# A change to a kernel

A Trainium2 kernel in raw Bass. Each change is traced through the code before it is run; then its result is given, and at the end why.

## The inputs

From the reference program:

~~~python
D_MODEL = 1024
BATCH = 1
SEQ = 256
DEPTH = 2
DEC_BATCH = 8
DEC_SEQ = 8
PAST_LEN = 1024
PAGE_SIZE = 128
N_EVEN = (DEPTH + 1) // 2
N_ODD = DEPTH // 2
ALPHA = (2.0 * DEPTH) ** 0.25
BETA = (8.0 * DEPTH) ** -0.25
D_FF = 2816
ROPE_BASE = 10000.0
MLA_HEADS = 8
MLA_Q_RANK = 256
MLA_KV_RANK = 128
MLA_NOPE = 64
MLA_ROPE = 32
MLA_V = 64
Q_BLOCK = 128
RET_HEADS = 4
RET_DK = 64
RET_DV = 128
RET_CHUNK = 64
GLA_HEADS = 4
GLA_DK = 64
GLA_DV = 128
GLA_GATE_RANK = 16
GLA_TAU = 16.0
GLA_CHUNK = 64
SSM_HEADS = 16
SSM_HEADDIM = 64
SSM_GROUPS = 2
SSM_DSTATE = 128
SSM_CONV = 4
SSM_CHUNK = 64
SSM_INNER = SSM_HEADS * SSM_HEADDIM
SSM_CONV_DIM = SSM_INNER + 2 * SSM_GROUPS * SSM_DSTATE
EVEN_SPLITS = (MLA_Q_RANK, MLA_KV_RANK, MLA_ROPE, RET_HEADS * RET_DK, RET_HEADS * RET_DK, RET_HEADS * RET_DV, RET_HEADS * RET_DV)
EVEN_IN = sum(EVEN_SPLITS)
EVEN_MIX = MLA_HEADS * MLA_V + RET_HEADS * RET_DV
ODD_IN = sum(ODD_SPLITS)
ODD_MIX = GLA_HEADS * GLA_DV + SSM_INNER
~~~

The reference program's inputs, by name, type and shape:

~~~text
x_prompt: float32 [1, 256, 1024]
x_sample: float32 [8, 8, 1024]
cache_mla_latent: float32 [1, 80, 128, 128]
cache_mla_krope: float32 [1, 80, 128, 32]
page_table: int32 [8, 8]
state_retention: float32 [1, 8, 4, 64, 128]
state_gla: float32 [1, 8, 4, 64, 128]
state_ssm: float32 [1, 8, 16, 128, 64]
state_conv: float32 [1, 8, 3, 1536]
c_prompt: float32 [1, 1024]
c_sample: float32 [8, 1024]
w_ada: float32 [2, 1024, 9216]
b_ada: float32 [2, 9216]
ln_g: float32 [2, 3, 1024]
ln_b: float32 [2, 3, 1024]
ffn_w1: float32 [2, 2, 1024, 2816]
ffn_w3: float32 [2, 2, 1024, 2816]
ffn_w2: float32 [2, 2, 2816, 1024]
w_in_even: float32 [1, 1024, 1952]
mla_q_norm: float32 [1, 256]
w_uq: float32 [1, 256, 768]
mla_kv_norm: float32 [1, 128]
w_uk: float32 [1, 128, 8, 64]
w_uv: float32 [1, 128, 8, 64]
ret_norm: float32 [1, 128]
w_out_even: float32 [1, 1024, 1024]
w_in_odd: float32 [1, 1024, 4128]
gla_w_gate: float32 [1, 16, 256]
gla_b_gate: float32 [1, 256]
gla_norm: float32 [1, 128]
ssm_conv_w: float32 [1, 4, 1536]
ssm_conv_b: float32 [1, 1536]
ssm_dt_bias: float32 [1, 16]
ssm_a_log: float32 [1, 16]
ssm_d: float32 [1, 16]
ssm_norm: float32 [1, 1024]
w_out_odd: float32 [1, 1536, 1024]
~~~

## The kernel

This version passes the check below. Parts that the changes do not touch are left out, as marked.

~~~python
from contextlib import ExitStack
import concourse.bass as bass
from concourse import mybir
import numpy as np
F32 = mybir.dt.float32
F32R = mybir.dt.float32r
U32 = mybir.dt.uint32
I32 = mybir.dt.int32
ALU = mybir.AluOpType
ACT = mybir.ActivationFunctionType
AX_X = mybir.AxisListType.X
P = 128
D = 1024
KD = D // P
TP, NSEQ, TS = 256, 8, 8
T = TP + NSEQ * TS
# ... lines 17 to 23 left out
RING = 3
# ... lines 25 to 31 left out
N_IN = {1: 4, 4: 8}
N_OUT = {1: 2, 4: 4}
MIXERS = (1, 4)
# ... lines 35 to 46 left out
PAST0 = BODY0[MIXERS[0]] + N_IN[MIXERS[0]]
# ... lines 48 to 52 left out
HM, RANK, NOPE, ROPE, VM = 8, 128, 64, 32, 64
QRANK = 256
HR, DKR, DVR = 4, 64, 128
PAGE, NPAGES = 128, 8
PAST = PAGE * NPAGES
ATT_SCALE = (NOPE + ROPE) ** -0.5
RMS_EPS = 1e-6
NTOK = 3
NS = NSEQ * TS
TOK = ((0, P), (P, P), (TP, NS))
GAMMA = 1.0 - np.exp2(-5.0 - np.arange(HR))
MASKED = -1e30
def packed(widths):
    at, out = 0, {}
    for name, width in widths:
        out[name] = (at, width)
        at += width
    return out, at
EVEN_CONSTS, N_EVEN_CONSTS = packed([
# ... lines 72 to 78 stand in the diff
    out = {}
    pos = np.concatenate([np.arange(TP), PAST + np.tile(np.arange(TS), NSEQ)]).astype(f)
    def rotary(width, copies):
        half = width // 2
        inv = (f(10000.0) ** (-np.arange(half, dtype=f) / f(half))).astype(f)
        ang = (pos[None, :] * inv[:, None]).astype(f)
        cos, sin = np.cos(ang).astype(f), np.sin(ang).astype(f)
        return np.tile(np.concatenate([cos, cos]), (copies, 1)), np.tile(np.concatenate([-sin, sin]), (copies, 1))
    out["cos_m"], out["sin_m"] = rotary(ROPE, P // ROPE)
    out["cos_r"], out["sin_r"] = rotary(DKR, P // DKR)
    i = np.arange(P)
    def swap(width):
        m = np.zeros((P, P), f)
        m[i, i // width * width + (i % width + width // 2) % width] = 1.0
        return m
    out["swap_m"], out["swap_r"] = swap(ROPE), swap(DKR)
    place = np.zeros((P, 2, P), f)
    place[i % ROPE, 0, i] = 1.0
    place[(i % ROPE + ROPE // 2) % ROPE, 1, i] = 1.0
# ... lines 98 to 109 stand in the diff
    decay_s = np.zeros((P, HR, NS))
    tail = np.zeros((P, NTOK, HR))
    lead = np.zeros((P, HR, TS))
    same = (col[:, None] // TS == col[None, :] // TS) & (col[:, None] <= col[None, :])
    for h in range(HR):
        g = GAMMA[h]
        diag = np.where(step >= 0, g ** np.maximum(step, 0), 0.0)
        decay_p[:, h, 0] = decay_p[:, h, 2] = diag
        decay_p[:, h, 1] = g ** (step + P)
        decay_s[:NS, h] = np.where(same, g ** np.maximum(col[None, :] - col[:, None], 0), 0.0)
        tail[:, 0, h], tail[:, 1, h] = g ** (TP - 1 - i), g ** (P - 1 - i)
        tail[:NS, 2, h] = g ** (TS - 1 - col % TS)
        lead[64 * (h % 2):64 * (h % 2) + 64, h] = g ** (1 + np.arange(TS))
    out["decay_p"], out["decay_s"] = decay_p.reshape(P, -1), decay_s.reshape(P, -1)
    out["tail"], out["lead"] = tail.reshape(P, -1), lead.reshape(P, -1)
    out["rows"] = (i[:, None] // ROPE == np.arange(4)[None, :])
# ... lines 126 to 134 left out
HALVES = (64, 32, 16, 8, 4, 2, 1, 0)
ODD_CONSTS, N_ODD_CONSTS = packed([
# ... lines 137 to 140 left out
def odd_constants():
    i = np.arange(P)
    out = {}
    restart = np.ones((P, T))
    restart[:, [0, P, *range(TP, T, TS)]] = 0.0
    out["restart"] = restart
    levels = np.zeros((P, len(HALVES), P))
    for n, half in enumerate(HALVES):
# ... lines 149 to 161 left out
def param_columns():
    at, out = 0, {}
    for name, width in (("ln_g", NBLK * KD), ("ln_b", NBLK * KD), ("b_ada", NBLK * 24), ("c", KD * NC)):
        out[name] = (at, width)
        at += width
# ... lines 167 to 169 left out
def build(nc, d):
    ctx = ExitStack()
    with ctx:
        def sb(name, shape, dt=F32):
            return ctx.enter_context(nc.sbuf_tensor(name, shape, dt))
        def sem(name):
            return ctx.enter_context(nc.semaphore(name))
        ring = sb("ring", [P, RING, SLOT])
        x = sb("x", [P, KD, T])
        y = sb("y", [P, KD, T])
        sq = sb("sq", [P, 3, T])
        ysum = sb("ysum", [P, T])
        sqsum = sb("sqsum", [P, T])
        mean2 = sb("mean2", [P, T])
        var = sb("var", [P, T])
        rstd = sb("rstd", [P, T])
        silu_g = sb("silu_g", [P, 2, T])
        gated = sb("gated", [P, 3, NSEQ, TS])
        cols, n_params = param_columns()
        params = sb("params", [P, n_params])
        sc = sb("sc", [P, KD, 32])
        ada_raw = sb("ada_raw", [P, 2, 512])
        add_turn = sb("add_turn", [P, WIDE])
        ada = sb("ada", [P, 24, NC])
        modA = sb("modA", [P, KD, NC])
        modB = sb("modB", [P, KD, NC])
        gate = sb("gate", [P, KD, NC])
        ones_d = sb("ones_d", [P, P])
        eps_rms = sb("eps_rms", [P, 1])
        ident = sb("ident", [P, P])
# ... lines 200 to 205 stand in the diff
        def param(name, *shape):
            at, width = cols[name]
            v = params[:, at:at + width]
            return v.rearrange("p (a b) -> p a b", b=shape[-1]) if shape else v
        ln_g, ln_b = param("ln_g", KD), param("ln_b", KD)
        b_ada, cT = param("b_ada", 24), param("c", NC)
        hidden = arena[:, 0:KF * T].rearrange("p (f t) -> p f t", t=T)
        h_lo = sb("h_lo", [P, KD, T], F32R)
        hidden_lo = sb("hidden_lo", [P, KF, T], F32R)
        hidden_hi = sb("hidden_hi", [P, KF, T], F32R)
        w_hi = sb("w_hi", [P, 2, UNIT], F32R)
        w_lo = sb("w_lo", [P, 2, UNIT], F32R)
        h_hi = sb("h_hi", [P, KD, T], F32R)
        assert 2 * KF * T + 4 * UNIT + KD * T <= ARENA
        taken = [0]
        def lay(*shape, at=None, of=None):
            n = int(np.prod(shape))
            start = taken[0] if at is None else at
            if at is None:
                taken[0] += n
                assert taken[0] <= ARENA, taken
            v = (arena if of is None else of)[:, start:start + n]
            names = "abcd"[:len(shape)]
            if len(shape) == 1:
                return v
            return v.rearrange(f"p ({' '.join(names)}) -> p {' '.join(names)}", **dict(zip(names[1:], shape[1:])))
# ... lines 232 to 236 left out
        rq = lay(2, T)
        rk = lay(2, T)
        vn = lay(NTOK, HR * DVR)
        sgr = lay(HR, T)
        qn = lay(HM // 2, T)
        kr_rot = lay(T)
        q_ls = lay(NSEQ, HM * TS, at=0)
# ... lines 244 to 252 stand in the diff
        mix = lay(KD, T)
        lat = lay(T)
# ... lines 255 to 260 stand in the diff
        vmask = lay(NSEQ, DVR, of=h_flat, at=0)
        ro = lay(HR, T, of=h_flat, at=NSEQ * DVR)
        state_p = lay(HR // 2, DVR, of=h_flat, at=NSEQ * DVR + HR * T)
        q_lat = lay(HM, T, of=y_flat, at=0)
        o_lat = lay(HM, T, of=h_flat, at=0)
        ro_sq = [sq[:, 0, :], sq[:, 1, :], sq[:, 2, :], mean2[:]]
        ro_r = [silu_g[:, 0, :], silu_g[:, 1, :], var[:], rstd[:]]
        def even(name, *shape):
            at, width = EVEN_CONSTS[name]
            v = even_c[:, at:at + width]
            return v.rearrange("p (a b) -> p a b", b=shape[-1]) if shape else v
        w_uq, w_uk, w_uv = even("w_uq", HM * (NOPE + ROPE)), even("w_uk", RANK), even("w_uv")
        decay_p, decay_s = even("decay_p", 3 * P), even("decay_s", NS)
        place, mask_s, tail_c, lead_c = even("place", P), even("mask_s", NS), even("tail", HR), even("lead", TS)
# ... lines 275 to 278 left out
        gv = lay(NTOK, HR * DVR)
# ... lines 280 to 285 left out
        gktail = lay(NTOK, HR * DKR)
        st1 = lay(HR // 2, DVR)
        st2 = lay(HR // 2, DVR)
        gla_end = taken[0]
        assert gla_end >= KF * T
        odd_c = lay(N_ODD_CONSTS)
        state_g = lay(NSEQ, HR // 2, DVR)
# ... lines 293 to 297 left out
        dtx, dt, dtu, dts, dtp, ua = (lay(NTOK, HS) for _ in range(6))
# ... lines 299 to 319 left out
        def odd(name, *shape):
            at, width = ODD_CONSTS[name]
# ... lines 322 to 336 left out
        w_done = sem("w_done")
# ... lines 338 to 369 left out
        def ev(name):
            if name not in named:
                named[name] = sem(name)
            return named[name]
        def rows64(h):
            return slice(64 * (h % 2), 64 * (h % 2) + 64)
        dve_chain = sem("dve_chain")
# ... lines 377 to 392 left out
        def wait_landed(pe, n, i=0):
            past = len([m for m in range(PAST0, min(n + 1, PAST0 + NSEQ)) if m % RING == n % RING])
            pe.wait_ge(landed[n % RING], 16 * (n // RING + 1 + past * (NPAGES - 1)) + i * 16)
# ... lines 396 to 405 left out
        def past_of(b):
            return ring[:, (PAST0 + b) % RING, 0:NPAGES * 3 * PAGE].rearrange("p (j n) -> p j n", n=3 * PAGE)
        block = ctx.enter_context(nc.Block())
        @block.sync
        def _(sp):
            sp.dma_start(params[:], d["params"]).then_inc(s_load, 16)
            sp.dma_start(add_turn[:], d["add_turn"]).then_inc(s_load, 16)
            def stream(n0, src, first, count):
                width = src.shape[2]
                def one(s, i):
                    n = n0 + s
                    if n >= RING:
                        sp.wait_ge(w_done, n - RING + 1 + i * RING)
# ... lines 419 to 421 left out
            def load_past():
                for b in range(NSEQ):
                    n = PAST0 + b
                    sp.wait_ge(w_done, n - RING + 1)
# ... lines 426 to 431 left out
            for i in range(NBLK):
# ... lines 433 to 452 left out
                if i == 0:
                    sp.dma_start(ident[:], d["ident"]).then_inc(ev("even_landed"), 16)
# ... lines 455 to 461 left out
        def _(pe):
# ... lines 463 to 469 left out
            def conditioning(i):
                n0 = ADA0[i]
                for s in range(N_ADA):
# ... lines 473 to 480 left out
                    last.then_inc(w_done, 1)
# ... lines 482 to 484 left out
            def ffn(i):
# ... lines 486 to 492 left out
                def up(s, it):
                    for j in range(2):
# ... lines 495 to 505 left out
                        last.then_inc(unit_first if j == 0 else w_done, 1)
                slots(pe, N_UP, up)
                def down(s, it):
                    if d0 + s >= RING:
                        pe.wait_ge(y_done, d0 + s - RING + 1 + it * RING)
                    for j in range(2):
# ... lines 512 to 519 left out
                        last.then_inc(unit_first if j == 0 else w_done, 1)
# ... lines 521 to 529 left out
            def project(i, slot, banks, groups, halfway=None):
# ... lines 531 to 533 left out
                for g, (bank, what) in enumerate(zip(banks, groups)):
                    if g == 2 and halfway:
                        halfway()
                    for k in range(KD):
# ... lines 538 to 541 left out
                        else:
                            t0, size = TOK[what]
                            last = nc.tensor.matmul(ps[bank][0:size, :], h[:, k, t0:t0 + size], w[:, k, :],
                                                    start=(k == 0), stop=(k == KD - 1))
                last.then_inc(w_done, 1)
            def out_project(i, tiles, depth, parts):
                for k in range(KD):
# ... lines 549 to 557 left out
                    last.then_inc(w_done if k % tiles == tiles - 1 else out_tile, 1)
            def tiles_of(n):
                return [slice(m * P, (m + 1) * P) for m in range(n)]
            def group(out, pairs):
                for k, (lhs, rhs) in enumerate(pairs):
                    last = nc.tensor.matmul(out, lhs, rhs, start=(k == 0), stop=(k == len(pairs) - 1))
                return last
            def even_mixer(i):
# ... lines 566 to 599 left out
                for a in range(HM):
                    if a >= 4:
                        pe.wait_ge(ev("q_lat_copied"), a - 3)
                    group(ps[2 + a % 4][:, 0:T], [(w_uk[rows64(a), a // 2, :], qn[rows64(a), a // 2, :])])\
# ... lines 604 to 606 left out
                def prompt_scores(a):
# ... lines 608 to 610 left out
                    for tb in range(2):
                        keys = slice(0, P * (tb + 1))
                        q = slice(tb * P, (tb + 1) * P)
                        last = group(bank[:, tb * P:tb * P + P * (tb + 1)],
                                     [(q_lat[:, a, q], lat[:, keys]), (qr[:, a // 4, q], kr4[:, a % 4, keys])])
                    last.then_inc(ev("prompt_scores"), 1)
                def prompt_values(a):
# ... lines 618 to 620 left out
                    for m in range(3):
                        last = nc.tensor.transpose(ps[4 + a % 2][:, m * P:(m + 1) * P],
                                                   prob[:, a % 2, m * P:(m + 1) * P], ident[:])
# ... lines 624 to 629 left out
                    pt = [prob_t[:, a % 2, m * P:(m + 1) * P] for m in range(3)]
                    group(bank[:, 0:P], [(lat_n[:, 0, :], pt[0])])
                    group(bank[:, P:2 * P], [(lat_n[:, 0, :], pt[1]), (lat_n[:, 1, :], pt[2])])\
                        .then_inc(ev("prompt_o"), 1)
                prompt_scores(0)
                for a in range(HM):
                    if a + 1 < HM:
                        prompt_scores(a + 1)
# ... lines 638 to 669 stand in the diff
                pe.wait_ge(ev("values_copied"), 1)
                out_project(i, KD // N_OUT[i], KD, mix)
            def retention_like(q, k, name):
                pe.wait_ge(ev("rotated_r"), 1)
                for t, (t0, size) in enumerate(TOK):
                    for m in range(2):
                        last = nc.tensor.transpose(ps[1 + t][0:size, m * P:(m + 1) * P], k[:, m, t0:t0 + size], ident[:])
                last.then_inc(ev("ret_k_turned"), 1)
                pe.wait_ge(ev("rotated_m"), 1)
                def head_scores(a):
                    if a >= 2:
                        pe.wait_ge(ev("ret_decayed"), a - 1)
                    r, m, bank = rows64(a), a // 2, ps[4 + a % 2]
# ... lines 683 to 685 left out
                def head_values(a):
# ... lines 687 to 689 left out
                    r, m, bank = rows64(a), a // 2, ps[6 + a % 2]
                    s, v = scores[:, a % 2, :], slice(a * DVR, (a + 1) * DVR)
# ... lines 692 to 705 left out
                for a in range(HR):
                    v = slice(a * DVR, (a + 1) * DVR)
# ... lines 708 to 725 left out
            def odd_mixer(i):
# ... lines 727 to 803 left out
                pe.wait_ge(ev("xs_copied"), NTOK)
# ... lines 805 to 842 left out
                pe.wait_ge(ev("tail_ready"), NTOK)
# ... lines 844 to 877 left out
        def _(act):
# ... lines 879 to 883 left out
            def copy_raw(i, s):
                act.wait_ge(w_done, ADA0[i] + s + 1)
# ... lines 886 to 888 left out
            def modulate(i):
                src = y if i else x
# ... lines 891 to 893 left out
                for k in range(KD):
                    nc.scalar.activation(h[:, k, 0:TP], src[:, k, 0:TP], ACT.Identity, bias=modB[:, k, 0:1],
                                         scale=modA[:, k, 0:1]).then_inc(mod_prompt, 1)
                    if i not in MIXERS:
                        nc.scalar.activation(h_hi[:, k, 0:TP], src[:, k, 0:TP], ACT.Identity, bias=modB[:, k, 0:1],
                                             scale=modA[:, k, 0:1]).then_inc(h_hi_done, 1)
            def round_unit(i, up, s, j, it=0):
# ... lines 901 to 903 left out
                if before >= 2:
                    if j == 0:
                        act.wait_ge(unit_first, before // 2 + it * RING)
                    else:
                        act.wait_ge(w_done, n + it * RING)
# ... lines 909 to 915 left out
            def ffn(i):
                n0, f0 = BODY0[i], KF * ffn_index(i)
                def silu(s, j, it):
                    if j == 0:
                        act.wait_ge(unit_first, N_FFN * ffn_index(i) + s + 1 + it * RING)
                    else:
                        act.wait_ge(w_done, n0 + s + 1 + it * RING)
# ... lines 923 to 957 left out
            def norm(i):
# ... lines 959 to 964 left out
                nc.scalar.activation(rstd[:], rstd[:], ACT.Exp, scale=-0.5).then_inc(rstd_done, 1)
# ... lines 966 to 968 left out
            def copy(out, bank, scale=1.0):
                return nc.scalar.activation(out, bank, ACT.Copy, scale=scale)
            def even_mixer(i):
                n = BODY0[i]
                act.wait_ge(w_done, n + 1)
# ... lines 974 to 976 left out
                copy(kr[0:ROPE, :], ps[5][0:ROPE, 0:T]).then_inc(ev("even_in"), 1)
                act.wait_ge(w_done, n + 2)
# ... lines 979 to 981 left out
                copy(rk[:, 1, :], ps[3][:, 0:T], DKR ** -0.5).then_inc(ev("even_in"), 1)
                act.wait_ge(w_done, n + 3)
# ... lines 984 to 986 left out
                act.wait_ge(w_done, n + 4)
# ... lines 988 to 995 left out
                nc.scalar.activation(rstd[:], rstd[:], ACT.Exp, scale=-0.5).then_inc(ev("latent_r"), 1)
                act.wait_ge(ev("queries"), 1)
                for m, bank in enumerate((2, 4, 5, 6)):
                    copy(qn[:, m, :], ps[bank][:, 0:T])
                copy(qr[:, 0, :], ps[7][:, 0:T])
                copy(qr[:, 1, :], ps[0][:, 0:T]).then_inc(ev("queries_copied"), 1)
                for a in range(HR):
                    act.wait_ge(ev("ret_o"), a + 1)
                    copy(ro[:, a, :], ps[6 + a % 2][:, 0:T])
                    nc.scalar.activation(ro_sq[a], ps[6 + a % 2][:, 0:T], ACT.Square).then_inc(ev("ret_o_copied"), 1)
                act.wait_ge(ev("ret_ms"), 1)
                for a in range(HR):
                    last = nc.scalar.activation(ro_r[a], ps[1 + a][:, 0:T], ACT.Ln, bias=eps_rms[:], scale=D / DVR)
                chain(last)
                for a in range(HR):
                    last = nc.scalar.activation(ro_r[a], ro_r[a], ACT.Exp, scale=-0.5)
# ... lines 1012 to 1015 left out
                copy(lat_n[:, 0:2, :], ps[1][:, 0:2 * P].rearrange("p (a n) -> p a n", n=P))
                copy(lat_n[0:NS, 2, :], ps[1][0:NS, 2 * P:3 * P]).then_inc(ev("lat_copied"), 1)
                for a in range(HM):
                    act.wait_ge(ev("q_lat_made"), a + 1)
                    copy(q_lat[:, a, :], ps[2 + a % 4][:, 0:T]).then_inc(ev("q_lat_copied"), 1)
                def prompt_exp(a):
                    act.wait_ge(ev("prompt_max"), a + 1)
                    pr, u = prob[:, a % 2, :], a % 2
                    nc.scalar.activation(pr[:, 0:P], pr[:, 0:P], ACT.Exp, bias=stat[:, u, 0:1],
                                         accum_out=stat[:, 2 + u, 0:1])
                    nc.scalar.activation(pr[:, P:3 * P], pr[:, P:3 * P], ACT.Exp, bias=stat[:, u, 1:2],
                                         accum_out=stat[:, 2 + u, 1:2]).then_inc(ev("prompt_exp"), 1)
                prompt_exp(0)
                act.wait_ge(ev("ret_p_stored"), 16)
                for a in range(HM):
                    if a + 1 < HM:
                        prompt_exp(a + 1)
                    act.wait_ge(ev("prompt_turned"), a + 1)
# ... lines 1034 to 1056 stand in the diff
                last.then_inc(ev("values_copied"), 1)
                act.dma_start(d["out_lat"], lat[:]).then_inc(ev("even_stored"), 16)
                act.wait_ge(ev("rotated_m"), 1)
                act.dma_start(d["out_krope"], kr_rot[0:ROPE, :]).then_inc(ev("even_stored"), 16)
                act.wait_ge(ev("ret_state_new"), HR)
                act.dma_start(d["out_ret_s"], state_r[:]).then_inc(ev("even_stored"), 16)
                for k in range(KD):
                    square(i, k, 0)
            def odd_mixer(i):
                n = BODY0[i]
                def arrived(slot):
                    act.wait_ge(w_done, n + slot + 1)
                arrived(0)
                for m in range(2):
                    copy(gq[:, m, :], ps[BANKS_IN[m]][:, 0:T], DKR ** -0.5)
                for m in range(2):
                    last = copy(gk[:, m, :], ps[BANKS_IN[2 + m]][:, 0:T])
                last.then_inc(ev("odd_in"), 1)
                arrived(1)
                for t, (_, size) in enumerate(TOK):
                    last = copy(gv[0:size, t, :], ps[(6, 7, 0)[t]][0:size, :])
                last.then_inc(ev("odd_in"), 1)
                arrived(2)
                for m, bank in enumerate((3, 1, 2, 4)):
# ... lines 1081 to 1084 left out
                copy(dtx[:, 0:2, :], ps[6][:, 0:2 * HS].rearrange("p (a b) -> p a b", b=HS))
                copy(dtx[0:NS, 2, :], ps[6][0:NS, 2 * HS:3 * HS])
                copy(glr[0:GATE_RANK, :], ps[5][0:GATE_RANK, 0:T]).then_inc(ev("small_copied"), 1)
                act.wait_ge(ev("gate_made"), 1)
                act.wait_ge(xnew_done, KD * i)
                for m, bank in enumerate((7, 0)):
                    last = nc.scalar.activation(gla[:, m, :], ps[bank][:, 0:T], ACT.Identity,
                                                bias=odd("b_gate")[:, m:m + 1])
# ... lines 1093 to 1095 left out
                nc.scalar.activation(ge[:], ge[:], ACT.Ln, bias=1.0).then_inc(ev("gate_log"), 1)
# ... lines 1097 to 1099 left out
                nc.scalar.activation(dtu[:], dtu[:], ACT.Exp, scale=-1.0).then_inc(ev("dt_exp"), 1)
# ... lines 1101 to 1124 left out
                nc.scalar.activation(ge[:], ge[:], ACT.Exp, scale=1.0 / TAU).then_inc(ev("gla_exps"), 1)
# ... lines 1126 to 1148 left out
                def conv_first(f):
                    if f >= 2:
                        act.wait_ge(ev("conv_done"), f - 1)
                    nc.scalar.activation(acc[f % 2], xpad[:, f, 0:CONV_OUT], ACT.Identity,
                                         bias=odd("conv_b")[:, f:f + 1], scale=conv_w[:, 0, f:f + 1])\
# ... lines 1154 to 1166 left out
                for t, (_, size) in enumerate(TOK):
                    act.wait_ge(ev("xs_turned"), t + 1)
                    copy(bn[0:size, t, :], ps[4][0:size, 0:GROUPS * DSTATE]).then_inc(ev("bn_copied"), 1)
                for t, (_, size) in enumerate(TOK):
# ... lines 1171 to 1178 left out
                    if t:
                        for q in range(HS // heads):
                            k = HS // heads + q
                            act.wait_ge(ev("decay_made"), DECAYS[t] + k + 1)
                            nc.scalar.activation(sized(c_exp, t)[:, q * heads:(q + 1) * heads, :],
                                                 ps[5 + k % 2][:].rearrange("p (a n) -> p a n", n=size), ACT.Exp,
                                                 scale=float(D)).then_inc(ev("decay_copied"), 1)
# ... lines 1186 to 1190 left out
                    nc.scalar.activation(dec_p[:], ps[0][:, HS:2 * HS], ACT.Exp, scale=float(D)).then_inc(ev("tails"), 1)
# ... lines 1192 to 1233 left out
        def _(pool):
# ... lines 1235 to 1238 left out
            for i in range(NBLK):
                if i == MIXERS[0]:
                    pool.wait_ge(ev("even_in"), 3)
                    pool.wait_ge(w_done, BODY0[i] + N_IN[i])
# ... lines 1243 to 1250 left out
                if i == MIXERS[1]:
                    pool.wait_ge(ev("odd_in"), 2)
                    pool.wait_ge(w_done, BODY0[i] + N_IN[i])
# ... lines 1254 to 1265 left out
                for k in range(KD):
# ... lines 1267 to 1269 left out
                    nc.gpsimd.tensor_tensor(ysum[:], ysum[:], y[:, k, :], ALU.add).then_inc(sumy_done, 1)
# ... lines 1271 to 1273 left out
                    nc.gpsimd.tensor_tensor(sqsum[:], sqsum[:], sq[:, k % RING, :], ALU.add).then_inc(sumq_done, 1)
                for k in range(KD):
                    pool.wait_ge(xhat_done, KD * i + k + 1)
                    nc.gpsimd.tensor_scalar(x[:, k, :], y[:, k, :], ln_g[:, i, k:k + 1], ln_b[:, i, k:k + 1],
                                            ALU.mult, ALU.add).then_inc(xnew_done, 1)
        @block.vector
        def _(dve):
            links = [0]
            def link(ins):
                links[0] += 1
                ins.then_inc(dve_chain, 1)
                dve.wait_ge(dve_chain, links[0])
            def prepare(i):
# ... lines 1287 to 1289 left out
                shift, scale, gt = ada[:, 0:KD, :], ada[:, KD:2 * KD, :], ada[:, 2 * KD:3 * KD, :]
# ... lines 1291 to 1302 left out
                src = y if i else x
# ... lines 1304 to 1322 left out
            def residual(i, s, it):
# ... lines 1324 to 1333 left out
                nc.vector.tensor_tensor(samples(yt), gated[:, s % RING], samples(xt), ALU.add).then_inc(y_done, 1)
            def ffn(i):
# ... lines 1336 to 1355 left out
                def down(s, it):
                    for j in range(2):
                        if s == 0:
                            multiply(N_UP - 1, j, 0)
                        elif j:
                            dve.wait_ge(w_done, n0 + N_UP + s + it * RING)
# ... lines 1362 to 1368 left out
                dve.wait_ge(w_done, n0 + N_FFN)
                residual(i, N_DOWN - 1, 0)
            def norm(i):
                mean, msq = ps[BANK_MEAN][:, 0:T], ps[BANK_MSQ][:, 0:T]
                dve.wait_ge(mean2_done, i + 1)
                nc.vector.scalar_tensor_tensor(out=var[:], in0=msq, scalar=LN_EPS, in1=mean2[:],
                                               op0=ALU.add, op1=ALU.subtract).then_inc(var_done, 1)
# ... lines 1376 to 1390 left out
            def even_mixer(i):
# ... lines 1392 to 1425 left out
                for a in range(HR):
# ... lines 1427 to 1430 left out
                    nc.vector.tensor_tensor(scores[0:NS, a % 2, 3 * P:], ps[4 + a % 2][0:NS, 3 * P:3 * P + NS],
                                            decay_s[0:NS, a, :], ALU.mult).then_inc(ev("ret_decayed"), 1)
# ... lines 1433 to 1435 left out
                for a in range(HR):
                    dve.wait_ge(ev("ret_state_add"), a + 1)
                    for half in range(2):
                        st = state_r[rows64(a), 4 * half:4 * half + 4, a // 2, :]
                        last = nc.vector.scalar_tensor_tensor(
                            out=st, in0=st, scalar=float(GAMMA[a] ** TS),
                            in1=ps[5 + half][rows64(a), :].rearrange("p (b n) -> p b n", n=DVR),
                            op0=ALU.mult, op1=ALU.add)
# ... lines 1444 to 1449 left out
                def prompt_max(a):
# ... lines 1451 to 1454 left out
                    nc.vector.scalar_tensor_tensor(out=pr, in0=ps[2 + a % 2][:, 0:3 * P], scalar=ATT_SCALE,
                                                   in1=even("mask_p"), op0=ALU.mult, op1=ALU.add)\
                      .then_inc(ev("prompt_masked"), 1)
                    dve.wait_ge(ev("prompt_masked"), a + 1)
                    nc.vector.tensor_reduce(stat[:, u, 0:1], pr[:, 0:P], AX_X, ALU.max)
                    link(nc.vector.tensor_reduce(stat[:, u, 1:2], pr[:, P:3 * P], AX_X, ALU.max))
                    nc.vector.tensor_scalar(stat[:, u, :], stat[:, u, :], -1.0, None, ALU.mult)\
                      .then_inc(ev("prompt_max"), 1)
                def prompt_norm(a):
                    dve.wait_ge(ev("prompt_exp"), a + 1)
                    pr, u = prob[:, a % 2, :], a % 2
                    link(nc.vector.reciprocal(stat[:, 2 + u, :], stat[:, 2 + u, :]))
                    nc.vector.tensor_scalar(pr[:, 0:P], pr[:, 0:P], stat[:, 2 + u, 0:1], None, ALU.mult)
                    nc.vector.tensor_scalar(pr[:, P:3 * P], pr[:, P:3 * P], stat[:, 2 + u, 1:2], None, ALU.mult)\
                      .then_inc(ev("prompt_norm"), 1)
                prompt_max(0)
                for a in range(HM):
                    if a + 1 < HM:
                        prompt_max(a + 1)
                    prompt_norm(a)
                dve.wait_ge(ev("q_lat_copied"), HM)
# ... lines 1476 to 1500 stand in the diff
                nc.vector.memset(dtx[:], 0.0).then_inc(ev("dt_clear"), 1)
                nc.vector.memset(xpad[:, :, 0:CONV - 1], 0.0)
                nc.vector.tensor_copy(xpad[:, :, WP:].rearrange("p f (b t) -> p f b t", t=WS)[:, :, :, 0:CONV - 1], hist[:])
                nc.vector.memset(s_pair[:], 0.0)
                link(nc.vector.memset(s_samp[:], 0.0))
                dve.wait_ge(ev("small_copied"), 1)
                nc.vector.tensor_tensor(dtx[:], dtx[:], odd("dt_bias").unsqueeze(1).to_broadcast([P, NTOK, HS]), ALU.add)\
                  .then_inc(ev("dt_biased"), 1)
                dve.wait_ge(ev("dt_exp"), 1)
                link(nc.vector.tensor_scalar(dts[:], dtu[:], 2.0, None, ALU.add))
                link(nc.vector.reciprocal(dts[:], dts[:]))
# ... lines 1512 to 1514 left out
                for k in (13, 11, 9, 7, 5, 3):
                    link(nc.vector.scalar_tensor_tensor(out=dtp[:], in0=dtp[:], scalar=1.0 / k, in1=dtu[:],
                                                        op0=ALU.add, op1=ALU.mult))
                link(nc.vector.scalar_tensor_tensor(out=dtp[:], in0=dtp[:], scalar=1.0, in1=dts[:],
                                                    op0=ALU.add, op1=ALU.mult))
                link(nc.vector.tensor_scalar(dtx[:], dtx[:], 0.0, None, ALU.max))
                link(nc.vector.scalar_tensor_tensor(out=dt[:], in0=dtp[:], scalar=2.0, in1=dtx[:],
                                                    op0=ALU.mult, op1=ALU.add))
                link(nc.vector.scalar_tensor_tensor(out=ua[:], in0=dt[:], scalar=-1.0,
                                                    in1=e_a[:].unsqueeze(1).to_broadcast([P, NTOK, HS]),
# ... lines 1525 to 1528 left out
                for m in range(2):
                    last = nc.vector.tensor_tensor_scan(seg[:, m, :], odd("restart"), gla[:, m, :], 0.0, ALU.mult, ALU.add)
                link(last)
                def level_diff(k):
                    half = HALVES[k]
                    w = TP if half >= TS else T
                    v = seg[:, :, 0:w].rearrange("p m (n l) -> p m n l", l=2 * half)
                    nc.vector.tensor_tensor(ge[:, :, 0:w].rearrange("p m (n l) -> p m n l", l=2 * half), v,
                                            v[:, :, :, half - 1:half].to_broadcast([P, 2, w // (2 * half), 2 * half]),
# ... lines 1538 to 1579 left out
                nc.vector.tensor_copy(st1[:].rearrange("p a n -> p (a n)"), ps[0][:, 0:2 * DVR]).then_inc(ev("gla_state1"), 1)
# ... lines 1581 to 1588 left out
                for a in range(HR):
                    dve.wait_ge(ev("gla_state_add"), a + 1)
                    for half in range(2):
                        st = state_g[rows64(a), 4 * half:4 * half + 4, a // 2, :]
# ... lines 1593 to 1676 left out
                for b in range(NSEQ):
                    dve.wait_ge(ev("ssm_add_s"), b + 1)
                    st = ssm[:, b % 2, :]
# ... lines 1680 to 1686 left out
                dve.wait_ge(ev("y_kept"), NTOK)
# ... lines 1688 to 1698 left out
            def out_residual(i):
                tiles = KD // N_OUT[i]
                dve.wait_ge(xnew_done, KD * i)
                for k in range(KD):
                    if k % tiles == tiles - 1:
                        dve.wait_ge(w_done, OUT0[i] + k // tiles + 1)
# ... lines 1705 to 1719 left out
def kernel(**inputs):
# ... lines 1721 to 1761 left out
    lat = a["cache_mla_latent"][0]
# ... lines 1763 to 1814 left out
~~~

## The check

Each version is built for the chip and then run in the instruction-level simulator with its race detector on. The run must end, and the outputs must be finite and agree with the reference within bounds. A version can fail by a data race, a semaphore race, a deadlock, NaN or inf, wrong values, a read of memory that it has not written, or a refusal by the build. The simulator fills memory that was never written with NaN and refuses most reads of bytes that still belong to an earlier tile.

## Change 1, to the kernel above

~~~diff
--- before.py
+++ after.py
@@ -72,7 +72,7 @@
     ("w_uq", 2 * HM * (NOPE + ROPE)), ("w_uk", HM // 2 * RANK), ("w_uv", HM * VM),
     ("q_norm", 2), ("kv_norm", 1), ("ret_norm", 1),
     ("cos_m", T), ("sin_m", T), ("cos_r", T), ("sin_r", T), ("swap_m", P), ("swap_r", P), ("place", 2 * P),
-    ("mask_p", 3 * P), ("mask_s", NSEQ // 2 * NS), ("decay_p", HR * 3 * P), ("decay_s", HR * NS),
+    ("mask_p", 3 * P), ("mask_s", NSEQ * NS), ("decay_p", HR * 3 * P), ("decay_s", HR * NS),
     ("tail", NTOK * HR), ("lead", HR * TS), ("rows", 4)])
 def even_constants():
     f = np.float32
@@ -98,12 +98,11 @@
     out["place"] = place.reshape(P, -1)
     later = np.where(i[None, :] > i[:, None], f(MASKED), f(0))
     out["mask_p"] = np.concatenate([later, np.zeros((P, P), f), later], 1)
-    row_seq, row_t = i // 64, i % TS
+    row_t = i % TS
     col = np.arange(NS)
-    mask_s = np.full((P, NSEQ // 2, NS), MASKED, f)
-    for p in range(NSEQ // 2):
-        seen = (col[None, :] // TS == 2 * p + row_seq[:, None]) & (col[None, :] % TS <= row_t[:, None])
-        mask_s[:, p][seen] = 0.0
+    mask_s = np.full((P, NSEQ, NS), MASKED, f)
+    for b in range(NSEQ):
+        mask_s[:, b][(col[None, :] // TS == b) & (col[None, :] % TS <= row_t[:, None])] = 0.0
     out["mask_s"] = mask_s.reshape(P, -1)
     step = i[None, :] - i[:, None]
     decay_p = np.zeros((P, HR, 3, P))
@@ -200,6 +199,7 @@
         sample_of = sb("sample_of", [P, NSEQ])
         pages = sb("pages", [1, NSEQ * NPAGES], I32)
         stat = sb("stat", [P, 4, 2])
+        stat_s = sb("stat_s", [P, 2, 8])
         with nc.sbuf_tensor("h", [P, KD, T], F32) as h, nc.sbuf_tensor("arena", [P, ARENA], F32) as arena:
             pass
         ps = [ctx.enter_context(nc.psum_tensor(f"ps{b}", [P, 512], F32)) for b in range(8)]
@@ -244,9 +244,7 @@
         q_rs = lay(NSEQ, HM * TS, at=NSEQ * HM * TS)
         prob = lay(2, 3 * P, at=4 * T)
         prob_t = lay(2, 3 * P, at=4 * T + 6 * P)
-        prob_s = lay(PAST + NS, at=4 * T + 12 * P)
-        prob_st = lay(NPAGES + 1, P, at=4 * T + 12 * P + PAST + NS)
-        assert 12 * P + PAST + NS + (NPAGES + 1) * P <= (2 + 2 + 4) * T + NTOK * HR * DVR
+        assert 12 * P <= (2 + 2 + 4) * T + NTOK * HR * DVR
         taken[0] = KF * T
         even_c = lay(N_EVEN_CONSTS)
         state_r = lay(NSEQ, HR // 2, DVR)
@@ -255,6 +253,9 @@
         qr = lay(2, T)
         kr4 = lay(4, T)
         lat_n = lay(NTOK, RANK)
+        prob_s = lay(2, PAST + NS)
+        inverse = lay(2, P)
+        prob_st = lay(NPAGES + 2, NS)
         ktail = lay(NTOK, HR * DKR, of=y_flat, at=0)
         scores = lay(2, 3 * P + NS, of=y_flat, at=NTOK * HR * DKR)
         q_lead = lay(HR, NS, of=y_flat, at=NTOK * HR * DKR + 2 * (3 * P + NS))
@@ -638,32 +639,39 @@
                     prompt_values(a)
                 pe.wait_ge(ev("prompt_o_copied"), HM)
                 pe.wait_ge(ev("sample_q"), 1)
-                def sample_scores(p, b):
-                    wait_landed(pe, PAST0 + 2 * p + b)
-                    ql, qro, past = q_ls[:, 2 * p + b, :], q_rs[0:64, 2 * p + b, :], past_of(2 * p + b)
+                pe.wait_ge(ev("turned_clear"), 1)
+                def sample_scores(b):
+                    if b >= 2:
+                        pe.wait_ge(ev("sample_exp"), b - 1)
+                    wait_landed(pe, PAST0 + b)
+                    u = b % 2
+                    ql, qro, past = q_ls[:, b, :], q_rs[0:64, b, :], past_of(b)
                     for half in range(2):
                         pg = slice(4 * half, 4 * half + 4)
-                        group(ps[2 + half][rows64(b), :], [(ql, past[:, pg, 0:PAGE]),
-                                                           (qro, past[0:64, pg, 2 * PAGE:3 * PAGE])])
-                    return group(ps[4][rows64(b), 0:NS], [(ql, lat[:, TP:T]), (qro, kr4[0:64, 0, TP:T])])
-                sample_scores(0, 0)
-                for p in range(NSEQ // 2):
-                    sample_scores(p, 1).then_inc(ev("sample_scores"), 1)
-                    if p + 1 < NSEQ // 2:
-                        pe.wait_ge(ev("sample_masked"), p + 1)
-                        sample_scores(p + 1, 0)
-                    pe.wait_ge(ev("sample_norm"), p + 1)
+                        group(ps[2 + 2 * u + half][0:NS, :], [(ql, past[:, pg, 0:PAGE]),
+                                                              (qro, past[0:64, pg, 2 * PAGE:3 * PAGE])])
+                    group(ps[1 + 6 * u][0:NS, 0:NS], [(ql, lat[:, TP:T]), (qro, kr4[0:64, 0, TP:T])])\
+                        .then_inc(ev("sample_scores"), 1)
+                for b in range(2):
+                    sample_scores(b)
+                for b in range(NSEQ):
+                    pe.wait_ge(ev("sample_inverse"), b + 1)
+                    u = b % 2
                     for j in range(NPAGES):
-                        nc.tensor.transpose(ps[5 + j // 4][:, (j % 4) * P:(j % 4 + 1) * P],
-                                            prob_s[:, j * P:(j + 1) * P], ident[:])
-                    nc.tensor.transpose(ps[7][0:NS, 0:P], prob_s[:, PAST:PAST + NS], ident[:])\
-                      .then_inc(ev("sample_turned"), 1)
-                    pe.wait_ge(ev("sample_turned_copied"), p + 1)
-                    for b in range(2):
-                        q, past = rows64(b), past_of(2 * p + b)
-                        group(ps[0][:, q], [(past[:, j, PAGE:2 * PAGE], prob_st[:, j, q]) for j in range(NPAGES)]
-                              + [(lat_n[0:NS, 2, :], prob_st[0:NS, NPAGES, q])]).then_inc(w_done, 1)
-                pe.wait_ge(ev("sample_o_copied"), NSEQ // 2)
+                        width = P if j < NPAGES - 1 else NS
+                        nc.tensor.matmul(ps[6][:, j * NS:j * NS + width], prob_s[0:NS, u, j * P:(j + 1) * P],
+                                         inverse[0:NS, u, 0:width], start=True, stop=True)
+                    if b:
+                        pe.wait_ge(ev("sample_o_copied"), b)
+                    nc.tensor.matmul(ps[0][0:NS, P:2 * P], prob_s[0:NS, u, PAST:PAST + NS], inverse[0:NS, u, :],
+                                     start=True, stop=True).then_inc(ev("sample_turned"), 1)
+                    pe.wait_ge(ev("sample_turned_copied"), b + 1)
+                    past, flat = past_of(b), prob_st[:].rearrange("p j n -> p (j n)")
+                    group(ps[0][:, 0:P], [(past[:, j, PAGE:2 * PAGE], flat[:, j * NS:j * NS + P]) for j in range(NPAGES)]
+                          + [(lat_n[0:NS, 2, :], flat[0:NS, NPAGES * NS:NPAGES * NS + P])]).then_inc(w_done, 1)
+                    if b + 2 < NSEQ:
+                        sample_scores(b + 2)
+                pe.wait_ge(ev("sample_o_copied"), NSEQ)
                 for a in range(HM):
                     last = group(ps[1 + a // 2][rows64(a), 0:T], [(w_uv[:, a * VM:(a + 1) * VM], o_lat[:, a, :])])
                 last.then_inc(ev("values"), 1)
@@ -1034,23 +1042,26 @@
                     copy(prob_t[:, a % 2, :], ps[4 + a % 2][:, 0:3 * P]).then_inc(ev("prompt_turned_copied"), 1)
                     act.wait_ge(ev("prompt_o"), a + 1)
                     copy(o_lat[:, a, 0:TP], ps[6 + a % 2][:, 0:TP]).then_inc(ev("prompt_o_copied"), 1)
-                for p in range(NSEQ // 2):
-                    act.wait_ge(ev("sample_scores"), p + 1)
-                    copy(prob_s[:, 0:512], ps[2][:], ATT_SCALE)
-                    copy(prob_s[:, 512:1024], ps[3][:], ATT_SCALE).then_inc(ev("sample_copied"), 1)
-                    act.wait_ge(ev("sample_max"), p + 1)
-                    nc.scalar.activation(prob_s[:], prob_s[:], ACT.Exp, bias=stat[:, 0, 0:1],
-                                         accum_out=stat[:, 2, 0:1]).then_inc(ev("sample_exp"), 1)
-                    act.wait_ge(ev("sample_turned"), p + 1)
-                    copy(prob_st[:, 0:4, :], ps[5][:].rearrange("p (a n) -> p a n", n=P))
-                    copy(prob_st[:, 4:8, :], ps[6][:].rearrange("p (a n) -> p a n", n=P))
-                    copy(prob_st[0:NS, 8, :], ps[7][0:NS, 0:P]).then_inc(ev("sample_turned_copied"), 1)
-                    act.wait_ge(w_done, PAST0 + 2 * p + 2)
-                    for b in range(2):
-                        t0 = TP + (2 * p + b) * TS
-                        last = copy(o_lat[:, :, t0:t0 + TS],
-                                    ps[0][:, rows64(b)].rearrange("p (a t) -> p a t", t=TS))
-                    last.then_inc(ev("sample_o_copied"), 1)
+                def sample_exp(b):
+                    act.wait_ge(ev("sample_max"), b + 1)
+                    u = b % 2
+                    for m, src in enumerate((ps[2 + 2 * u][0:NS, :], ps[3 + 2 * u][0:NS, :], prob_s[0:NS, u, PAST:PAST + NS])):
+                        last = nc.scalar.activation(prob_s[0:NS, u, 512 * m:min(512 * (m + 1), PAST + NS)], src, ACT.Exp,
+                                                    bias=stat_s[0:NS, u, 3:4], scale=ATT_SCALE,
+                                                    accum_out=stat_s[0:NS, u, 4 + m:5 + m])
+                    last.then_inc(ev("sample_exp"), 1)
+                sample_exp(0)
+                for b in range(NSEQ):
+                    if b + 1 < NSEQ:
+                        sample_exp(b + 1)
+                    act.wait_ge(ev("turned_clear"), 1)
+                    act.wait_ge(ev("sample_turned"), b + 1)
+                    copy(prob_st[:, 0:NPAGES, :], ps[6][:].rearrange("p (a n) -> p a n", n=NS))
+                    copy(prob_st[0:NS, NPAGES, :], ps[0][0:NS, P:P + NS]).then_inc(ev("sample_turned_copied"), 1)
+                    act.wait_ge(w_done, PAST0 + b + 1)
+                    t0 = TP + b * TS
+                    copy(o_lat[:, :, t0:t0 + TS], ps[0][:, 0:NS].rearrange("p (a t) -> p a t", t=TS))\
+                        .then_inc(ev("sample_o_copied"), 1)
                 act.wait_ge(ev("values"), 1)
                 for m in range(4):
                     last = copy(mix[:, m, :], ps[1 + m][:, 0:T])
@@ -1476,25 +1487,34 @@
                 nc.vector.tensor_copy(q_ls[:].rearrange("p b (a t) -> p b a t", t=TS),
                                       q_lat[:, :, TP:T].rearrange("p a (b t) -> p b a t", t=TS))
                 nc.vector.memset(q_rs[32:64], 0.0)
+                nc.vector.memset(prob_st[:, NPAGES:NPAGES + 2, :], 0.0).then_inc(ev("turned_clear"), 1)
                 for a in range(HM):
                     last = nc.vector.tensor_copy(
                         q_rs[0:ROPE].rearrange("p b (a t) -> p b a t", t=TS)[:, :, a, :],
                         qr[ROPE * (a % 4):ROPE * (a % 4 + 1), a // 4, TP:T].rearrange("p (b t) -> p b t", t=TS))
                 last.then_inc(ev("sample_q"), 1)
-                for p in range(NSEQ // 2):
-                    dve.wait_ge(ev("sample_scores"), p + 1)
-                    dve.wait_ge(ev("sample_copied"), p + 1)
-                    nc.vector.scalar_tensor_tensor(out=prob_s[:, PAST:PAST + NS], in0=ps[4][:, 0:NS], scalar=ATT_SCALE,
-                                                   in1=mask_s[:, p, :], op0=ALU.mult, op1=ALU.add)\
-                      .then_inc(ev("sample_masked"), 1)
-                    dve.wait_ge(ev("sample_masked"), p + 1)
-                    link(nc.vector.tensor_reduce(stat[:, 0, 0:1], prob_s[:], AX_X, ALU.max))
-                    nc.vector.tensor_scalar(stat[:, 0, 0:1], stat[:, 0, 0:1], -1.0, None, ALU.mult)\
-                      .then_inc(ev("sample_max"), 1)
-                    dve.wait_ge(ev("sample_exp"), p + 1)
-                    link(nc.vector.reciprocal(stat[:, 2, 0:1], stat[:, 2, 0:1]))
-                    nc.vector.tensor_scalar(prob_s[:], prob_s[:], stat[:, 2, 0:1], None, ALU.mult)\
-                      .then_inc(ev("sample_norm"), 1)
+                def sample_max(b):
+                    dve.wait_ge(ev("sample_scores"), b + 1)
+                    if b >= 2:
+                        dve.wait_ge(ev("sample_turned"), b - 1)
+                    u = b % 2
+                    st, new = stat_s[0:NS, u, :], prob_s[0:NS, u, PAST:PAST + NS]
+                    link(nc.vector.tensor_tensor(new, ps[1 + 6 * u][0:NS, 0:NS], mask_s[0:NS, b, :], ALU.add))
+                    for m, src in enumerate((ps[2 + 2 * u][0:NS, :], ps[3 + 2 * u][0:NS, :], new)):
+                        last = nc.vector.tensor_reduce(st[:, m:m + 1], src, AX_X, ALU.max)
+                    link(last)
+                    link(nc.vector.tensor_reduce(st[:, 3:4], st[:, 0:3], AX_X, ALU.max))
+                    nc.vector.tensor_scalar(st[:, 3:4], st[:, 3:4], -ATT_SCALE, None, ALU.mult).then_inc(ev("sample_max"), 1)
+                sample_max(0)
+                for b in range(NSEQ):
+                    if b + 1 < NSEQ:
+                        sample_max(b + 1)
+                    dve.wait_ge(ev("sample_exp"), b + 1)
+                    st = stat_s[0:NS, b % 2, :]
+                    link(nc.vector.tensor_reduce(st[:, 7:8], st[:, 4:7], AX_X, ALU.add))
+                    link(nc.vector.reciprocal(st[:, 7:8], st[:, 7:8]))
+                    nc.vector.tensor_scalar(inverse[0:NS, b % 2, :], ident[0:NS, :], st[:, 7:8], None, ALU.mult)\
+                      .then_inc(ev("sample_inverse"), 1)
                 out_residual(i)
             def odd_mixer(i):
                 dve.wait_ge(ev("odd_landed"), 48)
~~~

### Trace

**1. Hunks in order.**
- `mask_s` grows from 4·64 to 8·64 columns. It is now indexed by sequence, and `row_seq` is gone.
- `stat_s` [P,2,8] is added.
- `prob_s` (2×1088), `inverse` (2×128) and `prob_st` (10×64) get their own arena room, and the old overlays go.
- PE: one sequence per trip. Scores go to ps[2,3,1] or ps[4,5,7]. Scaled transposes go to ps[6] and ps[0] columns 128:256. Values go to ps[0] columns 0:128.
- - ACT: exp of the page scores is taken straight from PSUM, then come the turned copies and the `o_lat` copy.
- DVE: clears the tail of `prob_st`, then does max, sum and a scaled identity. `sample_copied`, `sample_masked` and `sample_norm` go; `turned_clear` and `sample_inverse` come.

**2. Space.** T=320 and KF·T=22·320=7040. The even constants now sum to 7092, `state_r` is 2048, `mix` 2560, `lat` 320, `qr` 640, `kr4` 1280 and `lat_n` 384, giving 21364. Adding 2176+256+640 gives 24436 floats. ARENA, SLOT and UNIT stand in left-out lines, so the limit cannot be formed. The retained assertion is 12·128=1536 against 8·320+3·512=4096, which holds. `stat_s` is 64 bytes a partition.

**3. Mask and scaling.** Row p is head p//8, time p%8, since `q_ls` is laid as `(a t)`. The mask tests `col//TS == b` and `col%TS <= row_t`, which is the causal rule for sequence b. Does adding it before scaling break anything? The new part is `ps + mask`, so a hidden entry is about -1e30. Exp receives 0.102·(-1e30) plus the bias, which gives 0. The bias is `-ATT_SCALE` times the raw maximum, and every visible score is scaled by the same `scale=ATT_SCALE`. The softmax is consistent. `col` is still defined for `same`, and no printed line uses `row_seq` any more.

**4. Shapes of the exp.** m=0 covers 0:512, m=1 covers 512:1024, and m=2 covers 1024:min(1536,1088)=1088. The sources are 512, 512 and 64 wide. The partial sums land in columns 4, 5 and 6, and DVE reduces `st[:, 4:7]`. All three are written before `sample_exp`; the increment is on the last ACT instruction, and that queue is strict FIFO.

**5. Scaled transpose.** For page j, lhsT is `prob_s[0:64,u,128j:128j+128]` and rhs is `inverse[0:64,u,0:width]`. The result is out[key,n]=prob[n,key]/sum[n] for n<64 and zero beyond, because `ident[0:NS, :]` is zero in columns 64:128. Page 0 writes ps[6] columns 0:128, page 1 writes 64:192, and page 7 writes 448:512. Does an overlapping write spoil a page? Page j+1 replaces only the zero upper half of page j, with `start=True`, and matmuls complete in program order. No write passes column 512. The new keys give ps[0][0:64,128:256], with K=64 and M=64.

**6. Unwritten bytes in the values matmul.** rhs for page j is flat columns 64j:64j+128. Page 7 reads 448:576 on all 128 partitions, so block 8 is read on partitions 64:128, which ACT never writes. The last pair reads 512:640 on partitions 0:64, so block 9 is read too. The line `nc.vector.memset(prob_st[:, NPAGES:NPAGES + 2, :], 0.0)` covers both on all partitions. PE and ACT each wait on `turned_clear`, so neither the read nor ACT's write into block 8 can precede it. Output columns 64:128 are finite leftovers and `copy` takes only `ps[0][:, 0:NS]`. Columns 0:64 collect exactly pages 0 to 7 plus the new keys.

**7. First trips by hand.** PE issues scores(0) and scores(1), so `sample_scores`=2. DVE runs sample_max(0) and sample_max(1), then waits `sample_exp`≥1. ACT's sample_exp(0) supplies it, and DVE raises `sample_inverse` to 1. PE turns 0, giving `sample_turned`=1. ACT, past sample_exp(1), copies, and `sample_turned_copied`=1. PE does the values, w_done=PAST0+1, then scores(2), whose `sample_exp`≥1 holds. ACT copies `o_lat`. DVE trip 1: sample_max(2) wants `sample_scores`≥3 and `sample_turned`≥1, both reached without anything from inverse(1). No cycle here.

**8. Middle and last.** At b=4, DVE calls sample_max(5), which wants `sample_scores`≥6. PE issues scores(5) after values(3), and that needs only inverse(3). At b=6, sample_max(7) wants scores 8, issued after values(5). At b=7 nothing further is called, and the counts reach 8 everywhere. PE's closing wait `sample_o_copied`≥8 is met.

**9. Ring.** Does scores(b+2) find its pages? The load of n=PAST0+b+2 waits w_done≥PAST0+b, and PE is at PAST0+b+1 then. At the start, loads PAST0 and PAST0+1 need at most PAST0-1, and all four input slots are already consumed. The refill for b+3 waits PAST0+b+1, raised by the last matmul of the values group, which comes after every read of slot b. One increment per sequence keeps the former total of 8.

**10. PSUM banks.** Scores(b+2) rewrite the banks of b. DVE's reads of them precede `sample_max`, ACT's follow it, and PE waits `sample_exp`≥b+1. While ACT reads 2,3 for an even b, DVE may read 4,5,7: different banks. ps[6] of trip b+1 follows `sample_turned_copied`≥b+1. For ps[0], could the new-key matmul hit ACT's `o_lat` read? `if b: pe.wait_ge(ev("sample_o_copied"), b)` stands directly before it. The values then wait for the turned copy, and ACT's `o_lat` copy waits w_done. The values group's first-matmul flag clears bits in ps[0], but the new-key columns are already copied and nothing accumulates there.

**11. Banks inherited.** ps[4] to ps[7] carry prompt results whose last ACT reads precede `prompt_o_copied`=8. ps[2,3] were read by prompt_max, finished before the prompt exp, transposes and values. ps[1] held the turned latent, copied under `lat_copied` earlier in the same ACT order. Afterwards ps[1..4] are reused for `values` only after ACT has ended all its exps.

**12. Reuse of the pairs.** prob_s[u] for b: DVE writes the tail after `sample_turned`≥b-1, i.e. after all transposes of b-2, and ACT's writes follow through `sample_max`. inverse[u] is written later in DVE's order than that same wait. stat_s columns 0:4: ACT's bias reads of b-2 ended with the `sample_exp` wait in DVE trip b-2, before sample_max(b). Columns 4:7: DVE's linked sum of b-2 precedes `sample_max` for b. Column 7 is read by the identity scaling, whose completion reaches DVE again through PE's `sample_turned`.

prob_st: ACT's copy for b+1 follows its own wait on w_done for b.

**13. Same-engine reads on DVE.** `new` is linked before the reductions. Among the three reductions only the last is linked; VectorE is strict FIFO with a pipe flush between ops, so the first two are finished when the last one signals. The max of three and the reciprocal are linked too.

**14. Operands.** Each new DVE instruction has at most one PSUM input, its SBUF operands start at partition 0, PSUM output comes only from PE, and all is fp32. `prob_s`, `inverse` and `prob_st` live in arena bytes unused by the other even tiles. Loads into the arena stand in left-out lines.

**15. Weighing.** No fault was found in the printed lines. The riskiest access is page 7's read of block 8 on partitions 64:128, closed by the memset under `turned_clear`; next is the shared ps[0], closed by the `sample_o_copied` wait. What remains is the unseen ARENA limit. The forecast is that the version passes.

Verdict before the run: it passes the check (chance of passing: 86 in 100).

### Result

The version passed the check.

## Why change 1 passed

A near version failed with a data race:

~~~text
PsumBankConflict: PSUM bank conflict (core 0): DVE READ(ps1) and the earlier PE WRITE(ps1) both use PSUM bank 1, partitions 0-31, and nothing orders them: the earlier instruction is PE instruction #2057 and engine DVE is only synchronized with PE instructions through #2052.
Prior Instruction I-2665 :  PE Matmult out=[dt.float32@ps1_set+64:[[512, 64], [1, 64]]] in=[dt.float32@arena_set+18996:[[27300, 128], [1, 64]], dt.float32@arena_set+64:[[27300, 128], [1, 64]]] start_tensor_calc=True stop_tensor_calc=False tile_size=(128, 64) tile_position=(0, 0) 
[cut]
~~~

From that version to this one:

~~~diff
--- before.py
+++ after.py
@@ -651,5 +651,5 @@
                         group(ps[2 + 2 * u + half][0:NS, :], [(ql, past[:, pg, 0:PAGE]),
                                                               (qro, past[0:64, pg, 2 * PAGE:3 * PAGE])])
-                    group(ps[1][0:NS, u * NS:(u + 1) * NS], [(ql, lat[:, TP:T]), (qro, kr4[0:64, 0, TP:T])])\
+                    group(ps[1 + 6 * u][0:NS, 0:NS], [(ql, lat[:, TP:T]), (qro, kr4[0:64, 0, TP:T])])\
                         .then_inc(ev("sample_scores"), 1)
                 for b in range(2):
@@ -662,5 +662,7 @@
                         nc.tensor.matmul(ps[6][:, j * NS:j * NS + width], prob_s[0:NS, u, j * P:(j + 1) * P],
                                          inverse[0:NS, u, 0:width], start=True, stop=True)
-                    nc.tensor.matmul(ps[7][0:NS, 0:P], prob_s[0:NS, u, PAST:PAST + NS], inverse[0:NS, u, :],
+                    if b:
+                        pe.wait_ge(ev("sample_o_copied"), b)
+                    nc.tensor.matmul(ps[0][0:NS, P:2 * P], prob_s[0:NS, u, PAST:PAST + NS], inverse[0:NS, u, :],
                                      start=True, stop=True).then_inc(ev("sample_turned"), 1)
                     pe.wait_ge(ev("sample_turned_copied"), b + 1)
@@ -1056,5 +1058,5 @@
                     act.wait_ge(ev("sample_turned"), b + 1)
                     copy(prob_st[:, 0:NPAGES, :], ps[6][:].rearrange("p (a n) -> p a n", n=NS))
-                    copy(prob_st[0:NS, NPAGES, :], ps[7][0:NS, 0:NS]).then_inc(ev("sample_turned_copied"), 1)
+                    copy(prob_st[0:NS, NPAGES, :], ps[0][0:NS, P:P + NS]).then_inc(ev("sample_turned_copied"), 1)
                     act.wait_ge(w_done, PAST0 + b + 1)
                     t0 = TP + b * TS
@@ -1498,5 +1500,5 @@
                     u = b % 2
                     st, new = stat_s[0:NS, u, :], prob_s[0:NS, u, PAST:PAST + NS]
-                    link(nc.vector.tensor_tensor(new, ps[1][0:NS, u * NS:(u + 1) * NS], mask_s[0:NS, b, :], ALU.add))
+                    link(nc.vector.tensor_tensor(new, ps[1 + 6 * u][0:NS, 0:NS], mask_s[0:NS, b, :], ALU.add))
                     for m, src in enumerate((ps[2 + 2 * u][0:NS, :], ps[3 + 2 * u][0:NS, :], new)):
                         last = nc.vector.tensor_reduce(st[:, m:m + 1], src, AX_X, ALU.max)
~~~

The change keeps two sequences in flight, so PE writes the scores of b+1 while DVE reads those of b. The easiest break is the new-key score tile. PE issues `for b in range(2): sample_scores(b)` with no wait on DVE between them, only the `wait_landed` for the pages, and DVE starts on `sample_scores` ≥ 1. `ps[1 + 6 * u][0:NS, 0:NS]` keeps this safe: sequence 0 uses bank 1 and sequence 1 uses bank 7. Bank reuse two sequences later is held by the `sample_exp` wait.

The near version put both in `ps[1][0:NS, u * NS:(u + 1) * NS]`. Its message names a PE write at ps1+64 whose inputs are arena+18996 and arena+64. With `lat` starting at 18740, these are `lat[:, TP:T]` and `q_ls[:, 1, :]`, so the write is the score of sequence 1. DVE was synchronized only through PE #2052. The four page matmuls of sequence 1 stand between that and #2057, so #2052 is the last score matmul of sequence 0. The only printed DVE read of ps1 behind that wait is the mask addition of sequence 0. Disjoint columns do not help, because a bank and 32-partition quadrant is the unit, as both the message and the Trainium skill's PSUM page say.

Bank 7 had held the scaled new-key transpose. That moved to `ps[0][0:NS, P:2 * P]`, and `pe.wait_ge(ev("sample_o_copied"), b)` keeps it off ACT's read of bank 0.

The trace in hindsight. Steps 1 and 10 decided it: step 1 listed separate banks for the two sequences in flight, ps[2,3,1] and ps[4,5,7], and step 10 checked ACT's reads against DVE's and closed shared bank 0 with the `sample_o_copied` wait. Neither named the overlap of sequence 1's score write with the mask read of sequence 0 as the reason for the split. Step 2's doubt about ARENA is settled: the build accepted the layout, and the message's row of 27300 is above the 24436 summed. Its offset 18996 equals 7040+7092+2048+2560+256. Step 13 inferred from the queue order and the pipe flush that the two unlinked reductions have finished. The skill page does not make the flush a visibility fence, and the simulator pass does not settle that for the chip. Steps 2 and 14 rested partly on left-out lines.

To carry over. When a loop is changed so that PE fills the scores of the next sequence while DVE or ACT reads the current one, check that every tile that PE fills with no wait on those reads lies in a different PSUM bank (or 32-partition quadrant) from the tiles being read, since disjoint columns of one bank and quadrant still conflict. Then check that whatever was moved to free a bank is ordered against the readers of its new bank.
